# A change to a kernel

A Trainium2 kernel in raw Bass. Each change is traced through the code before it is run; then its result is given, and at the end why.

## The inputs

From the reference program:

~~~python
D_MODEL = 1024
BATCH = 1
SEQ = 256
DEPTH = 1
CHUNK = 64
N_META = 16
Q_BLOCK = 128
N_PAD = Q_BLOCK - N_META
PREFIX = N_PAD + N_META
MIX_WIDTH = D_MODEL
RET_HEADS = 4
RET_DV = (MIX_WIDTH // 2) // RET_HEADS
RET_DK = RET_DV // 2
FOX_HEADS = 8
FOX_DH = (MIX_WIDTH // 2) // FOX_HEADS
D_FF = 2816
CONV_W = 3
ROPE_BASE = 10000.0
EPS = 1e-6
NEG = -1e30
RET_QK = RET_HEADS * RET_DK
RET_V = RET_HEADS * RET_DV
FOX_W = FOX_HEADS * FOX_DH
SPLIT_POINTS = (RET_QK, 2 * RET_QK, 2 * RET_QK + RET_V, 2 * RET_QK + 2 * RET_V,
                2 * RET_QK + 2 * RET_V + FOX_W, 2 * RET_QK + 2 * RET_V + 2 * FOX_W,
                2 * RET_QK + 2 * RET_V + 3 * FOX_W)
IN_WIDTH = 2 * RET_QK + 2 * RET_V + 3 * FOX_W + FOX_HEADS
DEPTH_2 = 2
SB_HEADS = 8
SB_HEAD_DIM = 64
SB_WIDTH = SB_HEADS * SB_HEAD_DIM
CONV_CH = D_MODEL // 2
CONV_K = 31
NORM_EPS = 1e-6
LN_EPS = 1e-5
IN_SIZES = [SB_WIDTH, SB_WIDTH, SB_WIDTH, CONV_CH, CONV_CH, D_MODEL, D_MODEL]
def setup_inputs(seed=0):
    out = dict(first_inputs(seed))
    for name, value in second_inputs(seed + 1).items():
        if name != "x":
            out[name + "_2"] = value
    return out
def setup_inputs(seed=0):
    import zlib
    import numpy as np
    out = dict(_drawn_inputs(seed))
    spreads = {}
    factors = {'ret_norm_g': 5.411,
     'ffn_norm_g': 3.419,
     'conv_b': 5.02,
     'conv_b_2': 3.576,
     'conv_ln_b_2': 6.626}
    for name, (base, spread) in spreads.items():
        noise = np.random.default_rng([zlib.crc32(name.encode()), seed]).standard_normal(out[name].shape)
        drawn = base * np.exp(spread * noise) if base else spread * noise
        out[name] = __import__('jax').numpy.asarray(drawn.astype(out[name].dtype))
    for name, factor in factors.items():
        out[name] = (out[name] * factor).astype(out[name].dtype)
    return out
~~~

## The kernel

This version passes the check below. Parts that the changes do not touch are left out, as marked.

~~~python
from contextlib import ExitStack
import numpy as np
import concourse.bass as bass
from concourse import mybir
F32 = mybir.dt.float32
F32R = mybir.dt.float32r
ALU = mybir.AluOpType
ACT = mybir.ActivationFunctionType
P = 128
D = 1024
DC = D // P
SEQ, META = 256, 16
T = META + SEQ
FF = 2816
FC = FF // P
# ... lines 16 to 18 left out
SB_H, SB_DH = 8, 64
CONV_W, CONV_K = 3, 31
CC = 4
PAD = 112
EPS, LN_EPS, NEG = 1e-6, 1e-5, -1e30
# ... lines 24 to 26 left out
BLK = [(0, 128), (128, 256), (256, 272)]
SB_AT = [0, 272, 416]
SBW = 432
FOX_AT = [0, 128, 384]
FOXW = 656
RET_FROM = [0, 80, 208]
# ... lines 33 to 36 left out
L_UPA, L_DNA, L_MIX, L_AC, L_WO, L_UPB, L_DNB = 0, 11, 15, 24, 26, 28, 39
PER_LAYER = 43
N_UP, N_DN, N_WO, N_QKV1, N_MIX, N_AC = 11, 4, 2, 6, 9, 2
# ... lines 40 to 55 left out
for name, n in [("later", T), ("mask", FOXW), ("dist", RETW), ("cos", T), ("sin", T), ("prob", FOXW),
                ("probT", SBW), ("fvT", 3 * 512), ("decay", 2 * T), ("wff", 64), ("fbias", 8), ("ff", 24),
                ("lf", 24), ("fe", 24), ("rtok", 4), ("mx", 4), ("nmx", 4), ("rsum", 4), ("rinv", 4)]:
# ... lines 59 to 63 left out
SC2 = {}
for name, n in [("kpad", CC * 384), ("u", CC * (CONV_K - 1 + T)), ("y", CC * T), ("soft", SBW),
                ("keep", SBW), ("attn", SBW)]:
    SC2[name] = (o, n)
    o += n
SC2_N = o
o = SC2["y"][0]
for name, n in [("gate", 2 * (T + 2)), ("act", 2 * T), ("up", T), ("prod", 2 * T)]:
# ... lines 72 to 77 stand in the diff
def build(nc, hT, meta2, w8, w11, wff, fbias, prm_d, cst1_d, cst_d, outT):
    ctx = ExitStack()
    with ctx:
        def sb(name, shape, dt=F32):
            return ctx.enter_context(nc.sbuf_tensor(name, shape, dt))
        def sem(name):
            return ctx.enter_context(nc.semaphore(name))
        raw = sb("raw", [P, 4, S11])
        whi = sb("whi", [P, 4, S11], F32R)
        wlo = sb("wlo", [P, 4, S11], F32R)
        h = sb("h", [P, DC, T])
        xh = sb("xh", [P, DC, T], F32R)
        xl = sb("xl", [P, DC, T], F32R)
        ah = sb("ah", [P, FC, T], F32R)
        al = sb("al", [P, FC, T], F32R)
        proj = sb("proj", [P, 24, T])
        vT = sb("vT", [P, 3, 512])
# ... lines 95 to 98 left out
        acc = sb("acc", [P, T])
        sq = sb("sq", [P, 2, T])
        rinv = sb("rinv", [P, T])
# ... lines 102 to 105 left out
        unseen = cst[:, 3 * P:3 * P + SBW]
# ... lines 107 to 118 left out
        kpad = s2("kpad").rearrange("p (c n) -> p c n", c=CC)
        u = s2("u").rearrange("p (c n) -> p c n", c=CC)
        y = s2("y").rearrange("p (c n) -> p c n", c=CC)
        soft, keep, attn = s2("soft"), s2("keep"), s2("attn")
# ... lines 123 to 126 left out
        W = [ctx.enter_context(nc.psum_tensor(f"W{i}", [P, 512], F32)) for i in range(4)]
        X = [ctx.enter_context(nc.psum_tensor(f"X{i}", [P, 512], F32)) for i in range(4)]
# ... lines 129 to 131 left out
        mm_done = sem("mm_done")
        evac_done = sem("evac_done")
        xh_ready, xl_ready = sem("xh_ready"), sem("xl_ready")
# ... lines 135 to 155 left out
        glu_sig, u_ready, conv_step = (sem(x) for x in ("glu_sig", "u_ready", "conv_step"))
        v2_mm, v2_ready = sem("v2_mm"), sem("v2_ready")
        z_mm, soft_step, sp_step, keep_ready, cum_mm, arg_ready, attn_ready, o_mm, o_hi, o_lo = (
            sem(x) for x in ("z_mm", "soft_step", "sp_step", "keep_ready", "cum_mm", "arg_ready",
                             "attn_ready", "o_mm", "o_hi", "o_lo"))
        ln_step, ln_sum, ln_mm, ln_cent, ln_sq, ln_var, ln_sqrt, ln_rcp, ln_norm, ln_silu, s_hi, s_lo = (
            sem(x) for x in ("ln_step", "ln_sum", "ln_mm", "ln_cent", "ln_sq", "ln_var", "ln_sqrt", "ln_rcp", "ln_norm",
                             "ln_silu", "s_hi", "s_lo"))
        sig_ready, mix_ready, mix_hi, mix_lo = (
            sem(x) for x in ("sig_ready", "mix_ready", "mix_hi", "mix_lo"))
        out_ready, out_sent = sem("out_ready"), sem("out_sent")
        block = ctx.enter_context(nc.Block())
        POOL_ALL, SHARED = (0, 1, 2, 3), (0, 2)
        def ahead(j, own, nxt):
            return (0, 3, *own) if j == 0 else (1, j - 1, *nxt)
        K8A, K8S, K11 = (S8, POOL_ALL), (S8, SHARED), (S11, SHARED)
        @block.sync
        def _(sp):
# ... lines 174 to 210 left out
            sp.wait_ge(out_ready, DC)
# ... lines 212 to 214 left out
        def _(pool):
            def lo(g, j, cols):
                pool.wait_ge(hi_ready[j], g + 1)
                pool.tensor_tensor(wlo[:, j, 0:cols], raw[:, j, 0:cols], whi[:, j, 0:cols].bitcast(F32),
                                   ALU.subtract).then_inc(lo_ready[j], 1)
            def los(n, g, kind):
                cols, slots = kind
                with pool.Fori(0, n) as i:
                    for j in slots:
                        lo(g + i, j, cols)
            los(N_QKV1, G_QKV1, K8A)
            los(N_WO, G_WO1, K8S)
            los(N_UP, G_UP1, K8S)
            los(N_DN, G_DN1, K11)
            with pool.Fori(0, LAYERS) as l:
                g = G_LAYER + PER_LAYER * l
# ... lines 231 to 237 stand in the diff
        @block.scalar
        def _(act):
            def hi(g, j, cols, first=False):
                act.wait_ge(raw_landed[j], 16 * g + 16)
                if not first:
                    act.wait_ge(mm_done, 4 * g + j - 3)
                act.activation(whi[:, j, 0:cols], raw[:, j, 0:cols], ACT.Copy).then_inc(hi_ready[j], 1)
            def hi_ahead(g, j, own, nxt):
                dg, slot, cols, _ = ahead(j, own, nxt)
                hi(g + dg, slot, cols, first=isinstance(g, int) and g + dg == 0)
            def warm_up(func):
                act.activation(warm[:, 1:2], warm[:, 0:1], func)
            def sqrt_stat(p):
                act.wait_ge(var_ready, p + 1)
                act.activation(rinv[:, :], rinv[:, :], ACT.Sqrt).then_inc(sqrt_ready, 1)
# ... lines 253 to 255 left out
            def square(p, m, b):
                act.activation(sq[:, b, :], h[:, bass.ds(m, 1), :], ACT.Square).then_inc(sq_ready, 1)
# ... lines 258 to 306 left out
            def fox_exp(hd):
                act.wait_ge(fl_max, hd + 1)
                for b, (a, e) in enumerate(BLK):
                    r = e - a
                    w = FOX_AT[b + 1] - FOX_AT[b] if b < 2 else T
                    ins = act.activation(prob[0:r, FOX_AT[b]:FOX_AT[b] + w], prob[0:r, FOX_AT[b]:FOX_AT[b] + w],
# ... lines 313 to 352 left out
            act.wait_ge(evac_done, 4 * N_QKV1)
            act.activation(proj[:, RG:RG + 4, :], proj[:, RG:RG + 4, :], ACT.Silu).then_inc(rg_ready, 1)
            act.wait_ge(rvar_ready, RET_H)
            act.activation(proj[:, RET_VAR:RET_VAR + 4, :], proj[:, RET_VAR:RET_VAR + 4, :],
                           ACT.Sqrt).then_inc(rsqrt_ready, 1)
            for hd in range(RET_H):
                act.wait_ge(ro_ready, hd + 1)
                act.activation(ah[:, hd, :], proj[:, RET_O + hd, :], ACT.Copy).then_inc(ro_hi, 1)
            out_proj(G_WO1, 1)
            sqrt_stat(1)
            ffn_up(G_UP1, 0, K8S, K11, conv=True)
            ffn_down(G_DN1, 2, K8S)
            sqrt_stat(2)
            for m in range(DC):
                act.wait_ge(trans_done, m + 2)
                act.wait_ge(acc_done, 8 * 3 + m - 1)
# ... lines 369 to 378 stand in the diff
                    act.activation(soft, soft, ACT.Ln, bias=1.0).then_inc(soft_step, 1)
                def weights(hd):
                    act.wait_ge(arg_ready, SB_H * l + hd + 1)
                    act.activation(attn, attn, ACT.Exp).then_inc(attn_ready, 1)
# ... lines 383 to 433 stand in the diff
                out_proj(ga + N_AC, p)
            with act.Fori(0, LAYERS) as l:
                g, p = G_LAYER + PER_LAYER * l, 4 + 3 * l
                sqrt_stat(p - 1)
                ffn_up(g + L_UPA, 1 + 2 * l, K8S, K11)
                ffn_down(g + L_DNA, p, K8A)
                sqrt_stat(p)
                mixer(g + L_MIX, l, p + 1)
                sqrt_stat(p + 1)
                ffn_up(g + L_UPB, 2 + 2 * l, K8S, K11)
                ffn_down(g + L_DNB, p + 2, K8S)
            sqrt_stat(3 + 3 * LAYERS)
        @block.vector
        def _(dve):
            def lo_ahead(g, j, own, nxt):
                dg, slot, cols, pools = ahead(j, own, nxt)
                if slot not in pools:
                    dve.wait_ge(hi_ready[slot], g + dg + 1)
                    dve.tensor_tensor(wlo[:, slot, 0:cols], raw[:, slot, 0:cols], whi[:, slot, 0:cols].bitcast(F32),
                                      ALU.subtract).then_inc(lo_ready[slot], 1)
            def norm_factor(p):
                dve.wait_ge(stat_mm, p + 1)
                dve.tensor_scalar(rinv[:, :], X[3][:, 0:T], 1.0 / D, EPS, ALU.mult, ALU.add).then_inc(var_ready, 1)
                dve.wait_ge(sqrt_ready, p + 1)
                dve.reciprocal(rinv[:, :], rinv[:, :]).then_inc(r_ready, 1)
            def scaled(out, bank, n, cols=(0, T)):
                dve.wait_ge(mm_done, n)
                return dve.tensor_tensor(out, W[bank][:, cols[0]:cols[1]], rinv[:, :], ALU.mult)
            def split_tail(p, m, b):
                dve.wait_ge(xh_ready, 8 * p + m + 1)
                dve.scalar_tensor_tensor(xl[:, bass.ds(m, 1), :], h[:, bass.ds(m, 1), :],
                                         prm[:, bass.ds(PRM_G + 8 * p + m, 1)],
                                         xh[:, bass.ds(m, 1), :].bitcast(F32), ALU.mult, ALU.subtract).then_inc(xl_ready, 1)
# ... lines 467 to 472 left out
                dve.tensor_tensor(acc[:, :], acc[:, :], sq[:, b, :], ALU.add).then_inc(acc_done, 1)
            def residual(p, m, b, bank, n, slabs, coef):
                dve.wait_ge(mm_done, n)
                dve.scalar_tensor_tensor(h[:, bass.ds(m, 1), :], W[bank][:, 0:T], coef, h[:, bass.ds(m, 1), :],
                                         ALU.mult, ALU.add).then_inc(evac_done, slabs)
                dve.wait_ge(evac_done, n)
                split_tail(p, m, b)
            def clear_sum():
                dve.memset(acc[:, :], 0.0).then_inc(acc_zero, 1)
            def ffn_up(g, f, p, own, nxt, conv=False):
                def group(i, own, nxt):
# ... lines 484 to 490 stand in the diff
                            scaled(gate[:, b, 2:T + 2], j, n).then_inc(evac_done, 1)
                        elif j % 2 == 0:
                            scaled(gate[:, b, 2:T + 2], j, n).then_inc(evac_done, 1)
                            dve.wait_ge(evac_done, n)
                            w = [prm[:, bass.ds(PRM_CW1 + CONV_W * c + k, 1)] for k in range(CONV_W)]
                            dve.tensor_scalar(actv[:, b, :], gate[:, b, 0:T], w[0], prm[:, bass.ds(PRM_CB1 + c, 1)],
                                              ALU.mult, ALU.add).then_inc(cv_step, 1)
                            dve.wait_ge(cv_step, 2 * c + 1)
                            dve.scalar_tensor_tensor(actv[:, b, :], gate[:, b, 1:T + 1], w[1], actv[:, b, :],
                                                     ALU.mult, ALU.add).then_inc(cv_step, 1)
                            dve.wait_ge(cv_step, 2 * c + 2)
                            dve.scalar_tensor_tensor(gate[:, b, 2:T + 2], gate[:, b, 2:T + 2], w[2], actv[:, b, :],
                                                     ALU.mult, ALU.add).then_inc(conv_ready, 1)
                        else:
                            scaled(upv, j, n).then_inc(evac_done, 1)
# ... lines 506 to 511 stand in the diff
                            dve.tensor_tensor(al[:, bass.ds(cc, 1), :], prod[:, j - 2, :],
                                              ah[:, bass.ds(cc, 1), :].bitcast(F32), ALU.subtract).then_inc(al_ready, 1)
                with dve.Fori(0, N_UP - 1) as i:
                    group(i, own, own)
                group(N_UP - 1, own, nxt)
            def ffn_down(g, p, nxt, coef):
                def group(i, nxt):
                    for j in range(4):
                        lo_ahead(g + i, j, K11, nxt)
# ... lines 521 to 542 left out
            def rows(b):
                return BLK[b][1] - BLK[b][0]
# ... lines 545 to 670 left out
            for hd in range(RET_H):
                dve.scalar_tensor_tensor(proj[:, RET_O + hd, :], proj[:, RET_O + hd, :], prm[:, PRM_RETG + hd:PRM_RETG + hd + 1],
                                         proj[:, RET_VAR + hd, :], ALU.mult, ALU.mult).then_inc(rn_step, 1)
            for hd in range(RET_H):
                dve.wait_ge(rn_step, 2 + hd)
                dve.tensor_tensor(proj[:, RET_O + hd, :], proj[:, RET_O + hd, :], proj[:, RG + hd, :],
                                  ALU.mult).then_inc(ro_ready, 1)
            for hd in range(RET_H):
                dve.wait_ge(ro_hi, hd + 1)
                dve.tensor_tensor(al[:, hd, :], proj[:, RET_O + hd, :], ah[:, hd, :].bitcast(F32),
                                  ALU.subtract).then_inc(ro_lo, 1)
# ... lines 682 to 685 left out
            ffn_up(G_UP1, 0, 1, K8S, K11, conv=True)
            ffn_down(G_DN1, 2, K8S, 1.0)
# ... lines 688 to 692 left out
            for m in range(DC):
                dve.scalar_tensor_tensor(h[:, m, META:T], h[:, m, META:T], prm[:, PRM_G + 16 + m:PRM_G + 17 + m],
                                         rinv[:, META:T], ALU.mult, ALU.mult).then_inc(trans_done, 1)
            for m in range(DC):
                dve.wait_ge(trans_done, m + 2)
                split_tail(3, m, m % 2)
            dve.memset(kpad[:, :, T:], 0.0).then_inc(zero_set, 1)
# ... lines 700 to 815 stand in the diff
                        ins = dve.tensor_tensor(proj[:, GCV + m, :], W[m % 4][:, 0:T], proj[:, GCV + m, :], ALU.mult)
                    ins.then_inc(evac_done, 1)
                    dve.wait_ge(evac_done, 4 * gb + j + 1)
                    for m in (2 * j, 2 * j + 1):
                        dve.tensor_tensor(proj[:, GSB + m, :], proj[:, GSB + m, :], proj[:, GCV + m, :],
                                          ALU.add).then_inc(mix_ready, 1)
                    for m in (2 * j, 2 * j + 1):
                        dve.wait_ge(mix_hi, DC * l + m + 1)
                        dve.tensor_tensor(al[:, DC + m, :], proj[:, GSB + m, :], ah[:, DC + m, :].bitcast(F32),
                                          ALU.subtract).then_inc(mix_lo, 1)
                out_proj(ga + N_AC, p)
# ... lines 827 to 839 left out
            for m in range(DC):
                dve.scalar_tensor_tensor(h[:, m, META:T], h[:, m, META:T], prm[:, PRM_G + 72 + m:PRM_G + 73 + m],
                                         rinv[:, META:T], ALU.mult, ALU.mult).then_inc(out_ready, 1)
        @block.tensor
        def _(pe):
# ... lines 845 to 847 left out
            def slab(g, j, rhs, out, at=0, start=True, stop=True, each=None):
                pe.wait_ge(lo_ready[j], g + 1)
                for k, (mh, ml) in enumerate(rhs):
# ... lines 851 to 855 left out
                    ins = pe.matmul(out, wlo[:, j, w], mh, start=False, stop=stop and k == len(rhs) - 1,
                                    skip_group_check=True)
                return ins
            X_RHS = [(xh[:, k, :], xl[:, k, :]) for k in range(DC)]
            A_RHS = [(ah[:, k, :], al[:, k, :]) for k in range(FC)]
            def stat(p):
                pe.wait_ge(acc_done, 8 * p + 8)
                pe.matmul(X[3][:, 0:T], ones, acc[:, :], start=True, stop=True, skip_group_check=True).then_inc(stat_mm, 1)
            def project(g, j, rhs, each=None, behind=3):
                emptied(4 * g + j - behind)
                slab(g, j, rhs, W[j][:, 0:T], each=each).then_inc(mm_done, 1)
# ... lines 867 to 892 left out
            def turn(out, c, src, b):
                a, e = BLK[b]
                if b < 2:
                    return pe.transpose(out[:, P * c:P * c + P], src[:, a:e], ident)
                return mm(out[0:16, P * c:P * c + P], src[:, a:e], ident, c == 0)
            def forget_logits():
# ... lines 899 to 901 left out
                for b, (a, e) in enumerate(BLK):
# ... lines 903 to 907 left out
                    ins = mm(X[2][0:r, 32 + b:33 + b], acc[:, a:e], ones[:, 0:1], False)
                ins.then_inc(ff_mm, 1)
            def fox_logits(hd):
# ... lines 911 to 918 left out
                def bias(out, b, m):
                    w = BLK[b][1]
                    for jb in range(b + 1):
                        a, e = BLK[jb]
                        lf = lf_s[0:e - a, 8 * jb + hd:8 * jb + hd + 1].to_broadcast([e - a, m])
                        ins = mm(out[:, a:w], lf, later[0:e - a, 0:w - a], False)
# ... lines 925 to 941 left out
            def fox_values(hd):
# ... lines 943 to 946 left out
                for b in range(3):
                    r = BLK[b][1] - BLK[b][0]
                    ins = mm(X[3][p0:p0 + 64, BLK[b][0]:T], fvT[0:r, b, 64 * hd:64 * hd + 64],
                             probT[0:r, SB_AT[b]:SB_AT[b] + T - BLK[b][0]], b == 0)
                ins.then_inc(fo_mm, 1)
            def ret_scores(hd):
# ... lines 953 to 958 left out
                for b in range(3):
# ... lines 960 to 962 left out
                    for half in range(2):
                        ins = mm(X[min(b, 1)][0:e - a, at:at + w], proj[p0:p0 + 32, ROTK + half, a:e],
                                 proj[p0:p0 + 32, ROTQ + half, RET_FROM[b]:T], b < 2 and half == 0)
                ins.then_inc(rs_mm, 1)
            def ret_values(hd):
# ... lines 968 to 972 left out
                for b in range(3):
                    r = BLK[b][1] - BLK[b][0]
                    ins = mm(X[2][:, RET_FROM[b]:T], vT[0:r, b, P * hd:P * hd + P],
# ... lines 976 to 985 left out
            for s in range(4 * N_QKV1):
# ... lines 987 to 992 left out
                if s == 11:
                    pe.wait_ge(evac_done, 12)
                    pe.wait_ge(var_ready, 1)
                    for b, bank in enumerate((0, 1, 3)):
                        for c in range(CC):
                            ins = turn(X[bank], c, proj[:, FV + c, :], b)
# ... lines 999 to 1005 left out
                if q in (8, 9):
                    pe.wait_ge(fl_max, FOX_H)
                    pe.wait_ge(evac_done, 20)
                    if q == 9:
                        pe.wait_ge(vt_ready, 4)
                    for b, bank in ((0, 0), (1, 1)) if q == 8 else ((2, 0),):
                        for c in range(CC):
                            ins = turn(X[bank], c, proj[:, RV + c, :], b)
                        ins.then_inc(vt_mm, 1)
# ... lines 1015 to 1022 left out
            ret_sums(2)
            ret_values(3)
            ret_sums(3)
            pe.wait_ge(fo_lo, CC)
            out_proj(G_WO1, A_RHS[CC:DC] + A_RHS[0:CC], (ro_lo, 0, CC))
            ffn_up(G_UP1, 1)
            ffn_down(G_DN1, 0)
            stat(2)
# ... lines 1031 to 1041 stand in the diff
                        ins = mm(X[bank][:, SB_AT[b]:SB_AT[b] + w], kpad[p0:p0 + 64, c, a:a + P],
                                 proj[p0:p0 + 64, QQ + c, a:T], b == 0)
                    ins.then_inc(z_mm, 1)
                def sums(hd):
                    bank = hd % 2
                    pe.wait_ge(keep_ready, SB_H * l + hd + 1)
                    for b in range(3):
                        for jb in range(b, 3):
                            r = BLK[jb][1] - BLK[jb][0]
                            w = T - P * jb
                            ins = mm(X[bank][:, SB_AT[b] + P * (jb - b):SB_AT[b] + P * (jb - b) + w],
                                     (trige if jb == b else ones)[0:r, :], keep[0:r, SB_AT[jb]:SB_AT[jb] + w], False)
                    ins.then_inc(cum_mm, 1)
                def values(hd):
                    c, p0 = hd // 2, 64 * (hd % 2)
                    pe.wait_ge(attn_ready, SB_H * l + hd + 1)
                    if hd == 0:
                        pe.wait_ge(v2_ready, 3 * l + 3)
                    elif p0 == 0:
                        pe.wait_ge(o_lo, CC * l + c)
                    for b in range(3):
                        r = BLK[b][1] - BLK[b][0]
# ... lines 1064 to 1094 stand in the diff
                def branch(ga, j, rhs):
                    emptied(4 * ga + j - 1)
# ... lines 1097 to 1108 stand in the diff
                out_proj(ga + N_AC, A_RHS[DC:2 * DC], (mix_lo, DC * l, 0), behind=(1, 2, 2, 3))
            with pe.Fori(0, LAYERS) as l:
                g, p = G_LAYER + PER_LAYER * l, 4 + 3 * l
                ffn_up(g + L_UPA, p - 1)
                ffn_down(g + L_DNA, 1 + 2 * l)
                mixer(g + L_MIX, l)
                ffn_up(g + L_UPB, p + 1)
                ffn_down(g + L_DNB, 2 + 2 * l)
            stat(3 + 3 * LAYERS)
def tiles(w, cols):
    k = w.shape[0] // P
    return w[:, cols].reshape(k, P, P).transpose(1, 0, 2).reshape(P, k * P)
def chunk_cols(start, n):
    return [np.arange(start + P * c, start + P * c + P) for c in range(n)]
def interleaved(a, b):
    return [x for pair in zip(a, b) for x in pair]
# ... lines 1125 to 1129 left out
def branch_slabs(w):
    cols = chunk_cols(0, DC)
# ... lines 1132 to 1134 left out
def constants():
# ... lines 1136 to 1138 left out
    unseen = np.ones((P, SBW))
    for b, (a, e) in enumerate(BLK):
        key, query = P * b + i[:, None], np.arange(P * b, T)[None, :]
# ... lines 1142 to 1159 left out
def kernel(**inputs):
# ... lines 1161 to 1165 left out
    order = chunk_cols(at[4], 12) + half_heads(at[0]) + half_heads(at[1]) + chunk_cols(at[2], 8)
    s8 = [tiles(w_in, c) for c in order]
    w_out = np.roll(a["w_out"][0], D // 2, axis=0)
    s8 += [tiles(w_out, c) for c in chunk_cols(0, DC)]
    s8 += [tiles(a["w_up"][0], c) for c in interleaved(chunk_cols(0, FC), chunk_cols(FF, FC))]
    s11 = down_slabs(a["w_down"][0])
    for l in range(LAYERS):
        for f in ("ffn1", "ffn2"):
# ... lines 1174 to 1181 stand in the diff
            s8 += up
            s11 += down_slabs(a[f + "_w_down_2"][l])
    s8 += s8[:4]
    gains = [a["attn_norm_g"][0], a["ffn_norm_g"][0], a["final_norm_g"]]
    for l in range(LAYERS):
        gains += [a["ffn1_norm_2"][l], a["mix_norm_2"][l], a["ffn2_norm_2"][l]]
    gains.append(a["final_norm_2"])
    prm = [chunked(g) for g in gains] + [chunked(a["ret_norm_g"][0])]
    prm.append(a["conv_w"][0].reshape(CONV_W, FC, P).transpose(2, 1, 0).reshape(P, FC * CONV_W))
    prm.append(chunked(a["conv_b"][0]))
    prm += [a["conv_w_2"][l].reshape(CONV_K, CC, P).transpose(2, 1, 0).reshape(P, CC * CONV_K) for l in range(LAYERS)]
# ... lines 1193 to 1214 left out
~~~

## The check

Each version is built for the chip and then run in the instruction-level simulator with its race detector on. The run must end, and the outputs must be finite and agree with the reference within bounds. A version can fail by a data race, a semaphore race, a deadlock, NaN or inf, wrong values, a read of memory that it has not written, or a refusal by the build. The simulator fills memory that was never written with NaN and refuses most reads of bytes that still belong to an earlier tile.

## Change 1, to the kernel above

~~~diff
--- before.py
+++ after.py
@@ -72,6 +72,25 @@
     SC2[name] = (o, n)
     o += n
 SC_N = max(SC1_N, SC2_N, o)
+G_GLU, G_V, G_QK = 8, 12, 20
+SB_FROM = 14
+LN_FROM = 28
+def tap_plan():
+    plan, done, last, n = [], [0] * CC, [None] * CC, 0
+    for s in range(4 * N_MIX):
+        room = 0 if s < 2 else 4 if s < G_GLU else 6 if s % 2 == 0 or s <= SB_FROM else 4
+        plan.append([])
+        while room and min(done) < CONV_K:
+            ready = [c for c in range(CC) if done[c] < CONV_K and s >= 2 * c + 2]
+            c = min(ready, key=lambda c: (done[c], c))
+            if not ready or (len(ready) == 1 and done[c] == CONV_K):
+                break
+            plan[-1].append((c, done[c], n, last[c]))
+            last[c], done[c], n, room = n, done[c] + 1, n + 1, room - 1
+    assert n == CC * CONV_K
+    return plan
+TAPS = tap_plan()
+print([len(x) for x in TAPS])
 FQ, FK, FV, RQ, RK, RV, RG = 0, 4, 8, 12, 14, 16, 20
 ROTQ, ROTK, RET_O, RET_VAR = 8, 10, 12, 0
 VV, QQ, GSB, GCV = 0, 4, 8, 16
@@ -231,7 +250,7 @@
                 los(N_UP, g + L_UPA, K8S)
                 los(N_DN, g + L_DNA, K11)
                 los(N_MIX, g + L_MIX, K8A)
-                los(N_AC, g + L_AC, K8S)
+                los(N_AC, g + L_AC, K8A)
                 los(N_WO, g + L_WO, K8S)
                 los(N_UP, g + L_UPB, K8S)
                 los(N_DN, g + L_DNB, K11)
@@ -369,10 +388,12 @@
                 split_x(3, m)
                 square(3, m, m % 2)
             def mixer(g, l, p):
-                def soften(hd, bank):
+                def soften(hd):
                     n = 3 * (SB_H * l + hd)
                     act.wait_ge(z_mm, SB_H * l + hd + 1)
-                    act.activation(soft, X[bank][:, 0:SBW], ACT.Abs).then_inc(soft_step, 1)
+                    if hd:
+                        act.wait_ge(keep_ready, SB_H * l + hd)
+                    act.activation(soft, X[hd % 2][:, 0:SBW], ACT.Abs).then_inc(soft_step, 1)
                     act.wait_ge(soft_step, n + 1)
                     act.activation(soft, soft, ACT.Exp, scale=-1.0).then_inc(soft_step, 1)
                     act.wait_ge(soft_step, n + 2)
@@ -383,51 +404,43 @@
                 def out_hi(c):
                     act.wait_ge(o_mm, SB_H * l + 2 * c + 2)
                     act.activation(ah[:, c, :], X[2][:, 0:T], ACT.Copy).then_inc(o_hi, 1)
-                for i in range(2):
-                    for j in range(4):
-                        hi_ahead(g + i, j, K8A, K8A)
-                        if j % 2:
-                            c = 2 * i + j // 2
-                            act.wait_ge(evac_done, 4 * (g + i) + j + 1)
-                            act.activation(proj[:, 4 + c, :], proj[:, 4 + c, :], ACT.Sigmoid).then_inc(glu_sig, 1)
-                for i in range(2, 5):
-                    for j in range(4):
-                        hi_ahead(g + i, j, K8A, K8A)
-                for i in range(4):
-                    for j in range(4):
-                        hi_ahead(g + 5 + i, j, K8A, K8A if i < 3 else K8S)
-                        if j == 0:
-                            if i:
-                                weights(2 * i - 1)
-                                out_hi(i - 1)
-                            soften(2 * i, 0)
-                        elif j == 2:
-                            weights(2 * i)
-                        elif j == 3:
-                            soften(2 * i + 1, 1)
+                for s in range(4 * N_MIX):
+                    hd, late = divmod(s - SB_FROM - 1, 2)
+                    if not late and 0 <= hd < SB_H:
+                        soften(hd)
+                    if not late and 1 <= hd <= SB_H:
+                        weights(hd - 1)
+                    if not late and hd >= 3 and hd % 2:
+                        out_hi((hd - 3) // 2)
+                    if s == LN_FROM + 3:
+                        for c in range(CC):
+                            act.wait_ge(ln_cent, CC * l + c + 1)
+                            act.activation(u[:, c, CONV_K - 1:], y[:, c, :], ACT.Square).then_inc(ln_sq, 1)
+                    if s == LN_FROM + 6:
+                        act.wait_ge(ln_var, l + 1)
+                        act.activation(acc[:, :], acc[:, :], ACT.Sqrt).then_inc(ln_sqrt, 1)
+                    hi_ahead(g + s // 4, s % 4, K8A, K8A)
+                    if s < G_GLU and s % 2:
+                        c = s // 2
+                        act.wait_ge(evac_done, 4 * g + s + 1)
+                        act.activation(proj[:, 4 + c, :], proj[:, 4 + c, :], ACT.Sigmoid).then_inc(glu_sig, 1)
+                    if s == G_GLU:
+                        act.preload_act_table_set("natural_log_exp_and_others")
                 ga = g + N_MIX
-                weights(SB_H - 1)
-                out_hi(CC - 1)
-                hi_ahead(ga, 0, K8S, K8S)
-                act.wait_ge(evac_done, 4 * ga)
-                act.activation(proj[:, GSB:GSB + DC, :], proj[:, GSB:GSB + DC, :], ACT.Sigmoid).then_inc(sig_ready, 1)
-                for c in range(CC):
-                    act.wait_ge(ln_cent, CC * l + c + 1)
-                    act.activation(u[:, c, CONV_K - 1:], y[:, c, :], ACT.Square).then_inc(ln_sq, 1)
-                act.activation(proj[:, GCV:GCV + DC, :], proj[:, GCV:GCV + DC, :], ACT.Sigmoid).then_inc(sig_ready, 1)
-                hi_ahead(ga, 1, K8S, K8S)
-                hi_ahead(ga, 2, K8S, K8S)
-                act.wait_ge(ln_var, l + 1)
-                act.activation(acc[:, :], acc[:, :], ACT.Sqrt).then_inc(ln_sqrt, 1)
-                hi_ahead(ga, 3, K8S, K8S)
+                hi_ahead(ga, 0, K8A, K8A)
                 for c in range(CC):
                     act.wait_ge(ln_norm, CC * l + c + 1)
                     act.activation(y[:, c, :], y[:, c, :], ACT.Silu, scale=prm[:, bass.ds(PRM_LNG + CC * l + c, 1)],
                                    bias=prm[:, bass.ds(PRM_LNB + CC * l + c, 1)]).then_inc(ln_silu, 1)
                     act.wait_ge(ln_silu, CC * l + c + 1)
                     act.activation(ah[:, CC + c, :], y[:, c, :], ACT.Copy).then_inc(s_hi, 1)
+                act.wait_ge(evac_done, 4 * ga)
+                for a in (GSB, GCV):
+                    act.activation(proj[:, a:a + DC, :], proj[:, a:a + DC, :], ACT.Sigmoid).then_inc(sig_ready, 1)
+                    hi_ahead(ga, 1 if a == GSB else 2, K8A, K8A)
+                hi_ahead(ga, 3, K8A, K8A)
                 for j in range(4):
-                    hi_ahead(ga + 1, j, K8S, K8S)
+                    hi_ahead(ga + 1, j, K8A, K8S)
                     for m in (2 * j, 2 * j + 1):
                         act.wait_ge(mix_ready, DC * l + m + 1)
                         act.activation(ah[:, DC + m, :], proj[:, GSB + m, :], ACT.Copy).then_inc(mix_hi, 1)
@@ -484,7 +497,6 @@
                     for j in range(4):
                         b, c = j // 2, 2 * i + j // 2
                         n = 4 * (g + i) + j + 1
-                        lo_ahead(g + i, j, own, nxt)
                         if j == 0:
                             dve.wait_ge(r_ready, p + 1)
                         if j % 2 == 0 and not conv:
@@ -506,6 +518,7 @@
                             dve.wait_ge(evac_done, n)
                             dve.wait_ge(act_ready, FC * f + c + 1)
                             dve.tensor_tensor(prod[:, b, :], actv[:, b, :], upv, ALU.mult).then_inc(prod_ready, 1)
+                        lo_ahead(g + i, j, own, nxt)
                         if j >= 2:
                             cc = 2 * i + j - 2
                             dve.wait_ge(ah_ready, FC * f + cc + 1)
@@ -700,116 +713,107 @@
             dve.memset(u[:, :, 0:CONV_K - 1], 0.0).then_inc(zero_set, 1)
             dve.wait_ge(zero_set, 7)
             def mixer(g, l, p):
-                def taps(k):
-                    for c in range(CC):
+                def taps(s):
+                    for c, k, own, before in TAPS[s]:
                         w = prm[:, bass.ds(PRM_CW2 + CC * CONV_K * l + CONV_K * c + k, 1)]
-                        n = CC * CONV_K * l + CC * k + c
-                        if isinstance(k, int) and k == 0:
+                        if k == 0:
                             dve.wait_ge(u_ready, CC * l + c + 1)
                             dve.tensor_scalar(y[:, c, :], u[:, c, 0:T], w, prm[:, bass.ds(PRM_CB2 + CC * l + c, 1)],
                                               ALU.mult, ALU.add).then_inc(conv_step, 1)
                         else:
-                            dve.wait_ge(conv_step, n - CC + 1)
+                            dve.wait_ge(conv_step, CC * CONV_K * l + before + 1)
                             dve.scalar_tensor_tensor(y[:, c, :], u[:, c, k:k + T], w, y[:, c, :], ALU.mult,
                                                      ALU.add).then_inc(conv_step, 1)
-                def keeps(hd, bank):
+                def keeps(hd):
                     n = SB_H * l + hd
                     dve.wait_ge(soft_step, 3 * n + 3)
-                    dve.scalar_tensor_tensor(keep, X[bank][:, 0:SBW], 0.0, soft, ALU.max, ALU.add).then_inc(sp_step, 1)
+                    if hd:
+                        dve.wait_ge(cum_mm, n)
+                    dve.scalar_tensor_tensor(keep, X[hd % 2][:, 0:SBW], 0.0, soft, ALU.max, ALU.add).then_inc(sp_step, 1)
                     dve.wait_ge(sp_step, n + 1)
                     dve.scalar_tensor_tensor(keep, unseen, 1.0, keep, ALU.subtract, ALU.mult).then_inc(keep_ready, 1)
-                def arguments(hd, bank):
+                def arguments(hd):
                     n = SB_H * l + hd
                     dve.wait_ge(cum_mm, n + 1)
-                    dve.scalar_tensor_tensor(attn, unseen, NEG, X[bank][:, 0:SBW], ALU.mult, ALU.add).then_inc(arg_ready, 1)
+                    if hd:
+                        dve.wait_ge(o_mm, n)
+                    dve.scalar_tensor_tensor(attn, unseen, NEG, X[hd % 2][:, 0:SBW], ALU.mult, ALU.add).then_inc(arg_ready, 1)
                 def out_lo(c):
                     dve.wait_ge(o_hi, CC * l + c + 1)
                     dve.tensor_tensor(al[:, c, :], X[2][:, 0:T], ah[:, c, :].bitcast(F32), ALU.subtract).then_inc(o_lo, 1)
-                for i in range(2):
-                    for j in range(4):
-                        c, n = 2 * i + j // 2, 4 * (g + i) + j + 1
-                        scaled(proj[:, c if j % 2 == 0 else 4 + c, :], j, n).then_inc(evac_done, 1)
-                        if j % 2:
+                ga = g + N_MIX
+                for s in range(4 * N_MIX):
+                    j, n = s % 4, 4 * g + s + 1
+                    hd, late = divmod(s - SB_FROM - 2, 2)
+                    if not late and 0 <= hd < SB_H:
+                        keeps(hd)
+                    if late and 0 <= hd < SB_H:
+                        arguments(hd)
+                    if s == LN_FROM:
+                        dve.wait_ge(conv_step, CC * CONV_K * (l + 1))
+                        dve.tensor_tensor(acc[:, :], y[:, 0, :], y[:, 1, :], ALU.add).then_inc(ln_step, 1)
+                        dve.tensor_tensor(sq[:, 0, :], y[:, 2, :], y[:, 3, :], ALU.add).then_inc(ln_step, 1)
+                        dve.wait_ge(ln_step, 5 * l + 2)
+                        dve.tensor_tensor(acc[:, :], acc[:, :], sq[:, 0, :], ALU.add).then_inc(ln_sum, 1)
+                    if s == LN_FROM + 2:
+                        dve.wait_ge(ln_mm, 2 * l + 1)
+                        dve.tensor_scalar(sq[:, 1, :], X[3][:, 0:T], 1.0 / (CC * P), None, ALU.mult).then_inc(ln_step, 1)
+                        dve.wait_ge(ln_step, 5 * l + 3)
+                        for c in range(CC):
+                            dve.tensor_tensor(y[:, c, :], y[:, c, :], sq[:, 1, :], ALU.subtract).then_inc(ln_cent, 1)
+                    if s == LN_FROM + 4:
+                        dve.wait_ge(ln_sq, CC * (l + 1))
+                        dve.tensor_tensor(acc[:, :], u[:, 0, CONV_K - 1:], u[:, 1, CONV_K - 1:], ALU.add).then_inc(ln_step, 1)
+                        dve.tensor_tensor(sq[:, 0, :], u[:, 2, CONV_K - 1:], u[:, 3, CONV_K - 1:], ALU.add).then_inc(ln_step, 1)
+                        dve.wait_ge(ln_step, 5 * l + 5)
+                        dve.tensor_tensor(acc[:, :], acc[:, :], sq[:, 0, :], ALU.add).then_inc(ln_sum, 1)
+                    if s == LN_FROM + 6:
+                        dve.wait_ge(ln_mm, 2 * l + 2)
+                        dve.tensor_scalar(acc[:, :], X[3][:, 0:T], 1.0 / (CC * P), LN_EPS, ALU.mult, ALU.add).then_inc(ln_var, 1)
+                    if s == LN_FROM + 7:
+                        dve.wait_ge(ln_sqrt, l + 1)
+                        dve.reciprocal(sq[:, 0, :], acc[:, :]).then_inc(ln_rcp, 1)
+                        dve.wait_ge(ln_rcp, l + 1)
+                        for c in range(CC):
+                            dve.tensor_tensor(y[:, c, :], y[:, c, :], sq[:, 0, :], ALU.mult).then_inc(ln_norm, 1)
+                    if s < G_GLU:
+                        c = s // 2
+                        scaled(proj[:, 4 + c if s % 2 else c, :], j, n).then_inc(evac_done, 1)
+                        if s % 2:
                             dve.wait_ge(glu_sig, CC * l + c + 1)
                             dve.tensor_tensor(u[:, c, CONV_K - 1:], proj[:, c, :], proj[:, 4 + c, :],
                                               ALU.mult).then_inc(u_ready, 1)
-                for k in range(3):
-                    taps(k)
-                for i in range(2, 5):
-                    for j in range(4):
-                        n = 4 * (g + i) + j + 1
-                        if i == 3:
-                            dve.wait_ge(mm_done, n)
-                            dve.scalar_tensor_tensor(proj[:, QQ + j, :], W[j][:, 0:T], SB_DH ** -0.5, rinv[:, :], ALU.mult,
-                                                     ALU.mult).then_inc(evac_done, 1)
-                        else:
-                            scaled(proj[:, VV + j, :] if i == 2 else kpad[:, j, 0:T], j, n).then_inc(evac_done, 1)
-                        taps(3 + 4 * (i - 2) + j)
-                        if i == 3 and j < 3:
-                            dve.wait_ge(v2_mm, 3 * l + j + 1)
-                            dve.tensor_copy(vT[0:rows(j), j, :], X[1 + j][0:rows(j), :]).then_inc(v2_ready, 1)
-                for i in range(4):
-                    for j in range(4):
-                        n = 4 * (g + 5 + i) + j + 1
-                        if j == 0 and i:
-                            arguments(2 * i - 1, 1)
-                        elif j == 1:
-                            keeps(2 * i, 0)
-                        elif j == 2:
-                            arguments(2 * i, 0)
-                        elif j == 3:
-                            keeps(2 * i + 1, 1)
-                        lo_ahead(g + 5 + i, j, K8A, K8A if i < 3 else K8S)
-                        scaled(proj[:, GSB + 4 * i + j, :], j, n).then_inc(evac_done, 1)
-                        taps(15 + 4 * i + j)
-                        if j == 0 and i:
-                            out_lo(i - 1)
-                ga = g + N_MIX
-                arguments(SB_H - 1, 1)
-                dve.wait_ge(conv_step, CC * CONV_K * (l + 1))
-                dve.tensor_tensor(acc[:, :], y[:, 0, :], y[:, 1, :], ALU.add).then_inc(ln_step, 1)
-                dve.tensor_tensor(sq[:, 0, :], y[:, 2, :], y[:, 3, :], ALU.add).then_inc(ln_step, 1)
-                dve.wait_ge(ln_step, 5 * l + 2)
-                dve.tensor_tensor(acc[:, :], acc[:, :], sq[:, 0, :], ALU.add).then_inc(ln_sum, 1)
-                out_lo(CC - 1)
-                lo_ahead(ga, 0, K8S, K8S)
-                dve.wait_ge(ln_mm, 2 * l + 1)
-                dve.tensor_scalar(sq[:, 1, :], X[3][:, 0:T], 1.0 / (CC * P), None, ALU.mult).then_inc(ln_step, 1)
-                dve.wait_ge(ln_step, 5 * l + 3)
-                for c in range(CC):
-                    dve.tensor_tensor(y[:, c, :], y[:, c, :], sq[:, 1, :], ALU.subtract).then_inc(ln_cent, 1)
+                    elif s < G_V:
+                        scaled(proj[:, VV + j, :], j, n).then_inc(evac_done, 1)
+                    elif s < G_QK and s % 2 == 0:
+                        dve.wait_ge(mm_done, n)
+                        dve.scalar_tensor_tensor(proj[:, QQ + (s - G_V) // 2, :], W[j][:, 0:T], SB_DH ** -0.5, rinv[:, :],
+                                                 ALU.mult, ALU.mult).then_inc(evac_done, 1)
+                    elif s < G_QK:
+                        scaled(kpad[:, (s - G_V) // 2, 0:T], j, n).then_inc(evac_done, 1)
+                    else:
+                        scaled(proj[:, GSB + s - G_QK, :], j, n).then_inc(evac_done, 1)
+                    if G_V < s <= G_V + 3:
+                        b = s - G_V - 1
+                        dve.wait_ge(v2_mm, 3 * l + b + 1)
+                        dve.tensor_copy(vT[0:rows(b), b, :], X[1 + b][0:rows(b), :]).then_inc(v2_ready, 1)
+                    taps(s)
+                    if late and hd >= 2 and hd % 2 == 0 and hd // 2 <= CC:
+                        out_lo(hd // 2 - 1)
                 def attn_gate(j):
                     for m in (2 * j, 2 * j + 1):
                         dve.wait_ge(mm_done, 4 * ga + j + 1)
                         dve.wait_ge(sig_ready, 2 * l + 1)
                         ins = dve.tensor_tensor(proj[:, GSB + m, :], W[m % 4][:, 0:T], proj[:, GSB + m, :], ALU.mult)
                     ins.then_inc(evac_done, 1)
-                attn_gate(0)
-                dve.wait_ge(ln_sq, CC * (l + 1))
-                dve.tensor_tensor(acc[:, :], u[:, 0, CONV_K - 1:], u[:, 1, CONV_K - 1:], ALU.add).then_inc(ln_step, 1)
-                dve.tensor_tensor(sq[:, 0, :], u[:, 2, CONV_K - 1:], u[:, 3, CONV_K - 1:], ALU.add).then_inc(ln_step, 1)
-                dve.wait_ge(ln_step, 5 * l + 5)
-                dve.tensor_tensor(acc[:, :], acc[:, :], sq[:, 0, :], ALU.add).then_inc(ln_sum, 1)
-                lo_ahead(ga, 1, K8S, K8S)
-                attn_gate(1)
-                dve.wait_ge(ln_mm, 2 * l + 2)
-                dve.tensor_scalar(acc[:, :], X[3][:, 0:T], 1.0 / (CC * P), LN_EPS, ALU.mult, ALU.add).then_inc(ln_var, 1)
-                lo_ahead(ga, 2, K8S, K8S)
-                attn_gate(2)
-                dve.wait_ge(ln_sqrt, l + 1)
-                dve.reciprocal(sq[:, 0, :], acc[:, :]).then_inc(ln_rcp, 1)
-                dve.wait_ge(ln_rcp, l + 1)
-                for c in range(CC):
-                    dve.tensor_tensor(y[:, c, :], y[:, c, :], sq[:, 0, :], ALU.mult).then_inc(ln_norm, 1)
-                lo_ahead(ga, 3, K8S, K8S)
-                attn_gate(3)
-                for c in range(CC):
-                    dve.wait_ge(s_hi, CC * l + c + 1)
-                    dve.tensor_tensor(al[:, CC + c, :], y[:, c, :], ah[:, CC + c, :].bitcast(F32),
+                for j in range(4):
+                    attn_gate(j)
+                    dve.wait_ge(s_hi, CC * l + j + 1)
+                    dve.tensor_tensor(al[:, CC + j, :], y[:, j, :], ah[:, CC + j, :].bitcast(F32),
                                       ALU.subtract).then_inc(s_lo, 1)
                 gb = ga + 1
                 for j in range(4):
-                    lo_ahead(gb, j, K8S, K8S)
+                    lo_ahead(gb, j, K8A, K8S)
                     for m in (2 * j, 2 * j + 1):
                         dve.wait_ge(mm_done, 4 * gb + j + 1)
                         dve.wait_ge(sig_ready, 2 * l + 2)
@@ -1031,11 +1035,10 @@
             def mixer(g, l):
                 def scores(hd):
                     c, p0, bank = hd // 2, 64 * (hd % 2), hd % 2
-                    if hd == 0:
-                        pe.wait_ge(evac_done, 4 * (g + 5))
-                    elif hd == 1:
+                    pe.wait_ge(evac_done, 4 * g + G_V + 2 * c + 2)
+                    if hd == 1:
                         pe.wait_ge(v2_ready, 3 * l + 3)
-                    else:
+                    elif hd >= 2:
                         pe.wait_ge(arg_ready, SB_H * l + hd - 1)
                     for b in range(3):
                         a, w = P * b, T - P * b
@@ -1064,31 +1067,6 @@
                         ins = mm(X[2][p0:p0 + 64, P * b:T], vT[0:r, b, 64 * hd:64 * hd + 64],
                                  attn[0:r, SB_AT[b]:SB_AT[b] + T - P * b], b == 0)
                     ins.then_inc(o_mm, 1)
-                for i in range(5):
-                    for j in range(4):
-                        project(g + i, j, X_RHS, each=(xl_ready, 8 * (4 + 3 * l), 0) if i == 0 and j == 0 else None)
-                        if i == 0 and j == 0:
-                            stat(4 + 3 * l)
-                        if i == 3 and j == 0:
-                            pe.wait_ge(evac_done, 4 * (g + 3))
-                            for b in range(3):
-                                for c in range(CC):
-                                    ins = turn(X[1 + b], c, proj[:, VV + c, :], b)
-                                ins.then_inc(v2_mm, 1)
-                for i in range(4):
-                    project(g + 5 + i, 0, X_RHS)
-                    if i:
-                        values(2 * i - 1)
-                    scores(2 * i)
-                    project(g + 5 + i, 1, X_RHS)
-                    sums(2 * i)
-                    project(g + 5 + i, 2, X_RHS)
-                    values(2 * i)
-                    scores(2 * i + 1)
-                    project(g + 5 + i, 3, X_RHS)
-                    sums(2 * i + 1)
-                ga = g + N_MIX
-                values(SB_H - 1)
                 def channel_sums(k):
                     pe.wait_ge(ln_sum, 2 * l + k)
                     mm(X[3][:, 0:T], ones, acc[:, :], True).then_inc(ln_mm, 1)
@@ -1097,12 +1075,31 @@
                     for half in range(2):
                         ins = slab(ga, j, rhs, W[(2 * j + half) % 4][:, 0:T], at=CC * half)
                     ins.then_inc(mm_done, 1)
-                channel_sums(1)
+                for s in range(4 * N_MIX):
+                    project(g + s // 4, s % 4, X_RHS, each=(xl_ready, 8 * (4 + 3 * l), 0) if s == 0 else None)
+                    if s == 0:
+                        stat(4 + 3 * l)
+                    if s == G_V:
+                        pe.wait_ge(evac_done, 4 * g + G_V)
+                        for b in range(3):
+                            for c in range(CC):
+                                ins = turn(X[1 + b], c, proj[:, VV + c, :], b)
+                            ins.then_inc(v2_mm, 1)
+                    hd, late = divmod(s - SB_FROM, 2)
+                    if not late and 2 <= hd < SB_H + 2:
+                        values(hd - 2)
+                    if not late and 1 <= hd < SB_H + 1:
+                        sums(hd - 1)
+                    if not late and 0 <= hd < SB_H:
+                        scores(hd)
+                    if s == LN_FROM + 1:
+                        channel_sums(1)
+                    if s == LN_FROM + 5:
+                        channel_sums(2)
+                ga = g + N_MIX
                 pe.wait_ge(o_lo, CC * l + CC)
                 for j in range(4):
                     branch(ga, j, A_RHS[0:CC])
-                    if j == 1:
-                        channel_sums(2)
                 pe.wait_ge(s_lo, CC * l + CC)
                 for j in range(4):
                     branch(ga + 1, j, A_RHS[CC:2 * CC])
@@ -1174,8 +1171,8 @@
             up = [tiles(w, c) for c in chunk_cols(0, FC) for w in (a[f + "_w_gate_2"][l], a[f + "_w_up_2"][l])]
             if f == "ffn2":
                 w = a["w_in_2"][l]
-                cols = (interleaved(chunk_cols(1536, 4), chunk_cols(2048, 4)) + chunk_cols(1024, 4) + chunk_cols(0, 8)
-                        + chunk_cols(2560, 16))
+                cols = (interleaved(chunk_cols(1536, 4), chunk_cols(2048, 4)) + chunk_cols(1024, 4)
+                        + interleaved(chunk_cols(0, 4), chunk_cols(512, 4)) + chunk_cols(2560, 16))
                 s8 += [tiles(w, c) for c in cols]
                 s8 += branch_slabs(a["w_attn_out_2"][l]) + branch_slabs(a["w_conv_out_2"][l])
                 s8 += [tiles(a["w_out_2"][l], c) for c in chunk_cols(0, DC)]
~~~

### Trace

1. The hunks, in diff order.
 - Top: `tap_plan()`, `TAPS`, `G_GLU, G_V, G_QK = 8, 12, 20`, `SB_FROM = 14`, `LN_FROM = 28`.
 - Pool: `N_AC` slabs change from `K8S` to `K8A`.
 - ACT mixer: one loop over s = 0..35, added waits, a table preload, reordered tail.
 - DVE `ffn_up`: `lo_ahead` moves later in each slab.
 - DVE mixer: taps by plan, attention and LN steps tied to s; buffers `y`, `u`, `soft`, `keep`, `attn`, `acc`, `sq`.
 - PE mixer: new score wait, pipelined `values`/`sums`/`scores` on X[0..2], LN sums on X[3].
 - Host: Q and K columns interleaved.

2. Tap plan. Slabs 2..7 take 4 each (24), 8..14 take 6 each (66 in all). Then 4 and 6 alternate: 70 at s=15, 96 at 20, 120 at 25, 124 at 26. This is CC*CONV_K = 124, so the assert holds. Could `min(ready)` see an empty list? At s=2 channel 0 is ready; from s=8 all four are, and the loop stops when `min(done)` reaches 31. It is never empty.

3. Tap waits. Channel c starts at s=2c+2 or later, and `u` of c is multiplied at s=2c+1; k=0 waits `u_ready`. Later taps wait `124*l + before + 1`, where `before` is the number of that channel's last tap in issue order. At s=2, channel 0 issues n=0..3, each waiting for the previous one. Only DVE increments `conv_step`, a strict FIFO engine per the Trainium skill's PSUM page. At s=28 DVE waits for 124*(l+1), with every tap already issued.

4. Columns. Slab 12 is Q0, 13 is K0, 18 is Q3, 19 is K3. DVE sends even s to `QQ + (s - G_V) // 2` and odd s to `kpad[:, (s - G_V) // 2]`. The host order `interleaved(chunk_cols(0, 4), chunk_cols(512, 4))` agrees. Gates run s=20..35 into proj 8..23, sixteen slots as before.

5. Does `scores` read Q or K too early? It waits `4 * g + G_V + 2 * c + 2`. For hd=0 this is 4g+14, slabs through 13 evacuated; for hd=6, 4g+20, through 19. Both operands are covered. The zero tail of `kpad` is untouched.

6. Banks X[1..3]. PE transposes V after project 12, having waited for 4g+12, so V slabs 8..11 are out. DVE copies X[1], X[2], X[3] at s=13, 14, 15. Scores(1) at s=16 writes X[1] after `v2_ready` 3l+3; values(0) waits for the same before X[2]. X[3] is not written again until s=29, behind `ln_sum`, which DVE issues at 28.

7. Single-buffered attention tensors, now pipelined deeper. Can `soft` be overwritten under DVE? `soften(hd)` waits `keep_ready` 8l+hd, so keeps(hd-1) has finished. `keep` is rewritten after `cum_mm` n, when sums(hd-1) has read it. `attn` is rewritten after `o_mm` n, when values(hd-1) has read it. All three are closed by the new lines.

8. Score banks. Scores(2) writes X[0] after `arg_ready` 8l+1, which follows arguments(0). ACT's Abs precedes `keeps` by `soft_step`, and sums(hd) follows `keep_ready`; ACT, DVE and PE never meet in that bank. Between scores(hd) and sums(hd) PE writes only the other bank and X[2], so the accumulation bits on which `sums` adds survive.

9. Cycle search, first trips:
 - PE 14: scores(0). ACT 15: soften(0). DVE 16: keeps(0).
 - PE 16: sums(0), scores(1). DVE 17: arguments(0). ACT 17: soften(1), weights(0).
 - PE 18: values(0), sums(1), scores(2). DVE 18 supplies keeps(1) before evacuating slab 18, and project 18 is already issued.

 ACT at s prepares slab s+3, waiting `mm_done` through slab s-1. Thus PE 16 needs ACT 13 and PE 18 needs ACT 15, both already passed. PE project s needs evacuation of s-4 only.

10. Middle and last trips. Values(1) at PE 20 feeds out_hi(0) at ACT 21, then out_lo(0) at DVE 21, which frees X[2] for values(2) at PE 22. Values(5) at 28, out_hi(2) and out_lo(2) at 29, values(6) at 30. Keeps(7) at 30, sums(7) at 30, arguments(7) and weights(7) at 31, values(7) at 32, out_hi(3) and out_lo(3) at 33. Nothing is skipped and no wait points forward.

11. LN. DVE 28 raises `ln_sum` 2l+1, PE 29 answers, DVE 30 centres `y`, ACT 31 squares into `u`, DVE 32 sums, PE 33, DVE and ACT 34, DVE 35. `ln_step` reaches 5l+2, 5l+3, 5l+5, matching the waits. `u` is overwritten after all taps. `acc` is rewritten at 32 after `ln_mm` 2l+1, so PE has read it; at 34 after 2l+2. X[3] is rewritten at PE 33 after `ln_sum` 2l+2, issued behind DVE's completed read.

12. Tail. ACT prepares slab 39, then silu and `s_hi`, then both sigmoids. Slab 40 waits `mm_done` 4ga+1, branch 0, needing `o_lo` and slab 36 from ACT 33. Slab 42 needs branch 2, which needs attn_gate(0), which needs the first `sig_ready`, already issued. Slab 43 needs branch 3 and attn_gate(1), whose preceding `s_hi` wait is met by the earlier silu loop. No cycle.

13. Low halves. Pool now makes all four slots for `N_AC`, and DVE's `lo_ahead(gb, j, K8A, K8S)` makes only slot 1 of the next group at j=2; the old `lo_ahead(ga, ...)` calls are gone. One producer remains per slab. The changeover on `lo_ready[1]` is ordered through `hi` and `mm_done`.

14. `ffn_up`. DVE makes a low half only at j=0 (slot 3) and j=2 (slot 1), for slab s+3. It now follows evacuation of slab s, which needs low halves only through s. Does the conv body wait on something behind it? It waits only `cv_step` and its own evacuation. ACT's `ffn_up` lines are left out; the printed ones show no loop.

15. Overlays. `y` shares columns with `gate` and `act`, now written from s=2. All `ffn_up` readers are done, as DVE waited `act_ready` and `ah_ready`. `preload_act_table_set` names a set the Trainium skill lists with exp and ln; the builder's own support for that call is not printed.

16. Forecast. No fault is found. The riskiest new access is PE's scores(hd) and DVE's rewrite of `attn` one head ahead, closed by `arg_ready` and `dve.wait_ge(o_mm, n)`. Residual doubt lies in omitted ACT lines and the preload call. The expected result is a pass.

Verdict before the run: it passes the check (chance of passing: 86 in 100).

### Result

The version passed the check.

## Why change 1 passed

A near version deadlocked:

~~~text
DeadlockException: Deadlock detected!
simulate(): machine quiescent with 41 timeline(s) still parked — deadlock:
  core 0 I-10670: parked on SemWait { wait: SyncWait { sync_type: semaphore, id: 109, ant_name: Some("lo_ready1"), wait_mode: sem_ge_reg, wait_value: None, wait_reg: Some("SP_tmp_428") }, receive_overhead_ns: 0 }
  core 0 I-2161: parked on SemWait { wait: SyncWait { sync_type: semaphore, id: 101, ant_name: Some("raw_landed1"), wait_mode: sem_ge_reg, wait_value: None, wait_reg: Some("Activation_tmp_2149") }, receive_overhead_ns: 4 }
[cut]
~~~

From that version to this one:

~~~diff
--- before.py
+++ after.py
@@ -251,5 +251,5 @@
                 los(N_DN, g + L_DNA, K11)
                 los(N_MIX, g + L_MIX, K8A)
-                los(N_AC, g + L_AC, K8S)
+                los(N_AC, g + L_AC, K8A)
                 los(N_WO, g + L_WO, K8S)
                 los(N_UP, g + L_UPB, K8S)
~~~

The rule comes from the code: every slab needs exactly one increment of `lo_ready[j]`, because `slab` waits `pe.wait_ge(lo_ready[j], g + 1)`. The place most easily broken is the two `N_AC` groups, ga and gb.

The old vector code made slots 1 and 3 there: `lo_ahead(g + 5 + i, j, K8A, K8A if i < 3 else K8S)` made slot 1 of ga, `lo_ahead(ga, j, K8S, K8S)` slot 3 of ga and slot 1 of gb, `lo_ahead(gb, j, K8S, K8S)` slot 3 of gb. The change removes the first two and turns the last into `lo_ahead(gb, j, K8A, K8S)`, which makes only slot 1 of the group after gb. `los(N_AC, g + L_AC, K8A)` now supplies those four slabs, with slots 0 and 2.

The near version kept `K8S` there, so nobody raised `lo_ready[1]` for ga. I-10670 waits on `lo_ready1`, its register named for SP: likely the slot's reload. I-2161, on Activation, waits on `raw_landed1`, likely for gb slot 1 in `hi_ahead(ga, 2, K8A, K8A)`. Branch 1 of ga is likely parked too; the printed part of the message does not name it. The values are in registers, and the SP lines are left out.

On a chip. No chip run of this version is shown, and a pass in the simulator leaves that open.

The trace in hindsight. Step 13 decided it: Pool makes all four slots, the old calls are gone, and one producer remains per slab.

Step 3 is false in "each waiting for the previous one": n=0 waits `u_ready`; only n=1..3 wait on the tap before.
Step 8 is false in "PE writes only the other bank and X[2]": between scores(hd) and sums(hd) it writes W banks, X[2] from hd=1, and X[3] at s=29 for hd=7, never the other score bank. The scored bank is still untouched.
Step 14 is false in "waits only `cv_step` and its own evacuation": `scaled` also waits `mm_done`, j=0 waits `r_ready`, and odd j waits `act_ready`.

Steps 9 and 12 rest on `emptied`, whose body is left out. The pass settles step 15's doubt about the preload call for this build.

To carry over. When calls that make an operand on one engine are removed or given a new slot set, list each slot of each group, including the first group after the changeover, and find exactly one remaining producer for the semaphore its consumer waits on.
